# A change to a kernel

A Trainium2 kernel in raw Bass. Each change is traced through the code before it is run; then its result is given, and at the end why.

## The inputs

From the reference program:

~~~python
D_MODEL = 1024
BATCH = 1
SEQ = 512
DEPTH = 2
GRID_W = 64
CTX_LEN = 256
HEAD_DIM = 64
NA_HEADS = 4
NA_WIN_R = 8
NA_WIN_C = 16
NA_QCB = 16
NA_BAND = 32
FNET_GROUPS = 4
FNET_GROUP_DIM = 64
SWA_HEADS = 4
SWA_KV_HEADS = 2
SWA_WINDOW = 128
SWA_BLOCK = 128
HGRN_HEADS = 4
HGRN_DK = 64
HGRN_DV = 64
HGRN_CHUNK = 64
ROPE_THETA = 10000.0
EPS = 1e-6
W_A = NA_HEADS * HEAD_DIM
W_B = FNET_GROUPS * FNET_GROUP_DIM
W_C = SWA_HEADS * HEAD_DIM
W_C_KV = SWA_KV_HEADS * HEAD_DIM
W_DK = HGRN_HEADS * HGRN_DK
W_DV = HGRN_HEADS * HGRN_DV
D_MIX = W_A + W_B + W_C + W_DV
IN_SPLITS = (W_A, W_A, W_A, W_B, W_C, W_C_KV, W_C_KV, W_DK, W_DK, W_DK, W_DV, W_DV)
D_IN = sum(IN_SPLITS)
D_FF = -(-8 * D_MODEL // (3 * 256)) * 256
kernel_name = "hybrid_natten_fnet_swa_hgrn2_dit"
F32 = jnp.float32
_drawn_inputs = setup_inputs
def setup_inputs(seed: int = 0) -> dict:
    key = jax.random.key(seed)
    ks = jax.random.split(key, 20)
    nrm = lambda k, shape, s: jax.random.normal(k, shape, F32) * s
    return {
        'x': nrm(ks[0], (BATCH, SEQ, D_MODEL), 1.0),
        'c': nrm(ks[1], (BATCH, D_MODEL), 1.0),
        'ctx': nrm(ks[2], (BATCH, CTX_LEN, D_MODEL), 1.0),
        'c_ctx': nrm(ks[3], (D_MODEL,), 1.0),
        'w_ada': nrm(ks[4], (DEPTH, D_MODEL, 6 * D_MODEL), 0.5 * D_MODEL ** -0.5),
        'b_ada': nrm(ks[5], (DEPTH, 6 * D_MODEL), 0.02),
        'g_pre_mix': 1.0 + nrm(ks[6], (DEPTH, D_MODEL), 0.1),
        'g_post_mix': 1.0 + nrm(ks[7], (DEPTH, D_MODEL), 0.1),
        'g_pre_ffn': 1.0 + nrm(ks[8], (DEPTH, D_MODEL), 0.1),
        'g_post_ffn': 1.0 + nrm(ks[9], (DEPTH, D_MODEL), 0.1),
        'w_in': nrm(ks[10], (DEPTH, D_MODEL, D_IN), D_MODEL ** -0.5),
        'w_out': nrm(ks[11], (DEPTH, D_MIX, D_MODEL), D_MIX ** -0.5),
        'na_rpb': nrm(ks[12], (DEPTH, NA_HEADS, 2 * NA_WIN_R - 1, 2 * NA_WIN_C - 1), 0.2),
        'w_fnet': nrm(ks[13], (DEPTH, W_B, W_B), W_B ** -0.5),
        'swa_sink': nrm(ks[14], (DEPTH, SWA_HEADS), 1.0),
        'hgrn_lb_logits': nrm(ks[15], (2, DEPTH, W_DK), 1.0),
        'hgrn_norm_g': 1.0 + nrm(ks[16], (DEPTH, W_DV), 0.1),
        'w_ffn_in': nrm(ks[17], (DEPTH, D_MODEL, 2 * D_FF), D_MODEL ** -0.5),
        'w_ffn_out': nrm(ks[18], (DEPTH, D_FF, D_MODEL), D_FF ** -0.5),
    }
def setup_inputs(seed=0):
    import zlib
    import numpy as np
    out = dict(_drawn_inputs(seed))
    spreads = {}
    factors = {'na_rpb': 8.0, 'swa_sink': 8.0, 'hgrn_lb_logits': 3.341}
    for name, (base, spread) in spreads.items():
        noise = np.random.default_rng([zlib.crc32(name.encode()), seed]).standard_normal(out[name].shape)
        drawn = base * np.exp(spread * noise) if base else spread * noise
        out[name] = __import__('jax').numpy.asarray(drawn.astype(out[name].dtype))
    for name, factor in factors.items():
        out[name] = (out[name] * factor).astype(out[name].dtype)
    return out
~~~

## The kernel

This version passes the check below. Parts that the changes do not touch are left out, as marked.

~~~python
from contextlib import ExitStack
import numpy as np
import concourse.bass as bass
from concourse import mybir
from concourse.alu_op_type import AluOpType as ALU
ACT = mybir.ActivationFunctionType
AX_X = mybir.AxisListType.X
F32 = mybir.dt.float32
F32R = mybir.dt.float32r
U8 = mybir.dt.uint8
P = 128
D = 1024
NC = D // P
LAT, CTX = 512, 256
TOK = LAT + CTX
DEPTH = 2
DFF = 2816
GRID_W, ROWS = 64, LAT // 64
HD = 64
EPS = 1e-6
NEG = -1e30
SCALE = HD ** -0.5
KA, VA, KS, VS, FF, FB, IV, QA, UB, QS, QD, GD = 0, 2, 4, 5, 6, 8, 10, 12, 14, 16, 18, 20
N_PROJ, N_PROJ_CTX = 22, 12
FFN_CHUNKS = (8, 8, 6)
N_OUT = NC
SH1, SC1, GT1, SH2, SC2, GT2 = (NC * i for i in range(6))
N_ADA = 6 * NC
ADA_FIRST = (SC1 + NC) // 2
G_PRE_MIX, G_POST_MIX, G_PRE_FFN, G_POST_FFN = range(4)
RPB_W = 64
RPB_PAD = 16
BAND = 32
BAND0 = (0, 8, 24, 32)
LEVELS = 7
KEYS = 640
STREAMS = ((0, LAT, 0), (LAT, TOK, 1))
def tile_counts(layer):
    g = layer * 49
    at = {"proj": g}
    g += N_PROJ // 2
    at["wout"] = g
    g += N_OUT // 2
    for p, kc in enumerate(FFN_CHUNKS):
        at["in", p] = g
        g += kc
        at["out", p] = g
        g += N_OUT // 2
    at["end"] = g
    return at
N_PAIRS = tile_counts(DEPTH - 1)["end"]
def backwards(ap):
    dims = [list(d) for d in ap.ap]
    step, n = dims[-1]
    return bass.AP(ap.tensor, ap.offset + step * (n - 1), dims[:-1] + [[-step, n]])
def attention_plan(kind, layer):
    return [(True, t) for t in range(4)] + ([(False, t) for t in range(2)] if layer < DEPTH - 1 else [])
def hybrid_kernel(nc, xT, cvec, wstream, adaT, badaT, gT, rpb, wf, sink, lbT, hgT, dftL, dftC, dftD, rotm,
                  rope, swamask, namask, lvmask, sqc, out):
    with ExitStack() as ctx:
        def sem(name):
            return ctx.enter_context(nc.semaphore(name))
        top = [(nc.sbuf_base + 63) // 64 * 64]
        ctx.enter_context(nc.sbuf_tensor("arena", [P, 212_600], U8))
        def region(nbytes):
            top[0] += nbytes
            return top[0] - nbytes
        def at(name, shape, dt, base, off=0):
            return nc.alloc_sbuf_tensor_at(name, shape, dt, offset=base + off)
        CH = TOK * 4
        r_x, r_h, r_big, r_f = region(NC * CH), region(2 * NC * CH), region(N_PROJ * CH), region(NC * CH)
        r_w, r_ada, r_cb = region(3 * 2 * D * 4), region(2 * D * 4), region(2 * D * 4)
# ... lines 73 to 81 left out
        tmp = at("tmp", [P, 2, TOK], F32, r_big, 18 * CH)
        lnms = at("lnms", [P, TOK], F32, r_big, 20 * CH)
        rstd = at("rstd", [P, TOK], F32, r_big, 21 * CH)
        f_t = at("f_t", [P, NC, TOK], F32, r_f)
        raw = at("raw", [P, 2, D], F32, r_w)
        w_hi = at("w_hi", [P, 2, NC, P], F32R, r_w, 2 * D * 4)
        w_lo = at("w_lo", [P, 2, NC, P], F32R, r_w, 4 * D * 4)
        ada_0 = [at("ada_0a", [P, 12, D], F32, r_big), at("ada_0b", [P, 4, D], F32, r_f)]
        ada_w = at("ada_w", [P, 2, D], F32, r_ada)
        c_b = at("c_b", [P, 2, D], F32, r_cb)
        small_top = [0]
        def small(name, shape, dt=F32):
            n = int(np.prod(shape[1:])) * (4 if dt == F32 else 1)
            small_top[0] += (n + 31) // 32 * 32
            assert small_top[0] <= 5700
            return at(name, shape, dt, r_sm, small_top[0] - (n + 31) // 32 * 32)
        consts = small("consts", [P, 3, P])
        ones, ident, blockones = consts[:, 0], consts[:, 1], consts[:, 2]
        ada_c = [small(f"ada_c{l}", [P, N_ADA, 2]) for l in range(DEPTH)]
# ... lines 101 to 153 left out
        ps = [ctx.enter_context(nc.psum_tensor(f"ps{i}", [P, 1024], F32)) for i in range(4)]
        ps_out = [ps[3][:, 0:512], ps[3][:, 512:1024]]
        ps_v = ps[2][:, 512:1024]
        raw_ld = [sem(f"raw_loaded{u}") for u in range(2)]
        w_hi_done, w_lo_done = sem("w_hi_done"), sem("w_lo_done")
        blk_done = sem("block_product_done")
        bank_free = [sem(f"block_bank_free{u}") for u in range(2)]
# ... lines 161 to 192 left out
        def by_pair(name):
            return [sem(f"{name}{p}") for p in range(2)]
# ... lines 195 to 202 left out
        TP = [tile_counts(l) for l in range(DEPTH)]
        full = [l < DEPTH - 1 for l in range(DEPTH)]
        width = [TOK if f else LAT for f in full]
        MIXERS = 4
# ... lines 207 to 213 left out
        def totals(p, i, off):
            if i == 0:
                return u_t[:, FF + p, 0:1], 2 * TOK
            return ha[p][:, 0, off:off + 1], TOK
        def turned(rows, m, blocks):
            step, n = rows.ap[1]
            return bass.AP(rows.tensor, rows.offset, [list(rows.ap[0]), [step + m, 2], [2 * m, blocks], [1, m]])
        def first_units(k):
            return ada_0[0][:, 2 * k:2 * k + 2] if k < 6 else ada_0[1][:, 2 * k - 12:2 * k - 10]
        @block.sync
        def _(sp):
            for v in range(2):
                sp.dma_start(c_b[:, v], bass.AP(cvec.tensor, v * D, [[0, P], [1, D]])).then_inc(s_cin, 16)
            for k in range(ADA_FIRST):
                if k == ADA_FIRST // 2 + 1:
                    sp.wait_ge(x_ld[0], 16)
                sp.dma_start(first_units(k), adaT[2 * k:2 * k + 2].rearrange("u p d -> p u d")).then_inc(ada_0_ld[k], 16)
                if k == ADA_FIRST // 2:
                    for u in range(2):
                        sp.dma_start(raw[:, u], wstream[u]).then_inc(raw_ld[u], 16)
            def stream(g0, g1):
                with sp.Fori(g0, g1) as g:
                    for u in range(2):
                        sp.wait_ge(w_lo_done, 2 * g + (u - 1))
                        sp.dma_start(raw[:, u], wstream[2 * g + u]).then_inc(raw_ld[u], 16)
            def mixer_tables(l):
                sp.wait_ge(blk_done, 2 * TP[l]["wout"])
                sp.dma_start(na_m[:], namask).then_inc(na_mask, 16)
                for cb in range(4):
                    if cb == 2:
                        sp.wait_ge(mix_done, MIXERS * l + 1)
                        sp.dma_start(sw_r[:], rotm).then_inc(rope_ld, 16)
                        sp.dma_start(sw_cs[:], rope).then_inc(rope_ld, 16)
                    if cb >= 2:
                        sp.wait_ge(na_bias, 4 * l + cb - 1)
                    for rq in range(ROWS):
                        off = (l * 15 + 7 - rq) * 4 * RPB_W + BAND0[cb] - 16 * cb + RPB_PAD
                        src = bass.AP(rpb.tensor, off, [[1, 16], [RPB_W, 4 * ROWS], [1, BAND]])
                        dst = na_r[16 * rq:16 * rq + 16, cb % 2].rearrange("p (n c) -> p n c", c=BAND)
                        sp.dma_start(dst, src).then_inc(na_ld[cb % 2], 16)
                sp.wait_ge(mix_done, MIXERS * l + 2)
                sp.dma_start(sw_m[:], swamask).then_inc(at_ld, 16)
                sp.dma_start(hmask_f[:], lvmask).then_inc(hg_ld, 16)
            first = 1
            for l in range(DEPTH):
                stream(first, TP[l]["wout"] + 2)
                mixer_tables(l)
                first = TP[l]["wout"] + 2
            stream(first, N_PAIRS)
            outT = out.rearrange("(c p) t -> p c t", p=P)
            for c in range(0, NC, 2):
                sp.wait_ge(x_upd, 2 * DEPTH * NC - NC + c + 2)
                sp.dma_start(outT[:, c:c + 2], x[:, c:c + 2, 0:LAT]).then_inc(s_out, 16)
            sp.wait_ge(s_out, 16 * NC // 2)
        @block.gpsimd
        def _(pool):
            def ada_loads(p0, n):
                with pool.Fori(p0, p0 + n) as q:
                    for u in range(2):
                        pool.wait_ge(ada_done, 4 * q + (2 * u - 1))
                        pool.dma_start(ada_w[:, u], adaT[2 * q + (2 * ADA_FIRST + u)]).then_inc(ada_ld[u], 16)
            chain = [0]
            def link(ins):
                chain[0] += 1
                ins.then_inc(pool_chain, 1)
                pool.wait_ge(pool_chain, chain[0])
            def squares(g0, b0, n, T):
                for b in range(b0, min(b0 + n, N_OUT - 1)):
                    pool.wait_ge(bank_free[b % 2], g0 + b // 2 + 2)
                    f = f_t[:, b, 0:T]
                    link(pool.tensor_tensor(sq[:, 1 if b == 0 else 0, 0:T], f, f, ALU.mult))
                    if b:
                        link(pool.tensor_tensor(sq[:, 1, 0:T], sq[:, 1, 0:T], sq[:, 0, 0:T], ALU.add))
                    if b == N_OUT - 2:
                        pool.sem_inc(sq_sum, 1)
            def hgrn_queries(l):
                T = width[l]
# ... lines 291 to 299 left out
                for i in range(LEVELS):
                    m = 1 << i
                    nq = T // (2 * m)
                    for p in range(2):
# ... lines 304 to 309 left out
                        a = bass.AP(a.tensor, a.offset + rows + 1, [list(a.ap[0]), [-rows - 1, 2], [2, nq], [0, m]])
                        pool.tensor_tensor(q, q, a, ALU.mult).then_inc(hg_q[p], 1)
                    if i:
                        off += TOK // m
# ... lines 314 to 380 left out
        def _(act):
            chain = [0]
            def link(ins):
                chain[0] += 1
                ins.then_inc(act_chain, 1)
                act.wait_ge(act_chain, chain[0])
            def split_hi(g, u):
                act.wait_ge(raw_ld[u], 16 * g + 32)
                act.wait_ge(blk_done, 2 * g + (u + 1))
                act.activation(w_hi[:, u].rearrange("p c n -> p (c n)"), raw[:, u], ACT.Copy).then_inc(w_hi_done, 1)
            def copy_phase(g0, n, dst, b0, T):
                with act.Fori(0, n) as i:
                    for u in range(2):
                        act.wait_ge(blk_done, 2 * i + (2 * g0 + u + 1))
                        act.activation(dst[:, 2 * i + (b0 + u), 0:T], ps[u][:, 0:T], ACT.Copy)\
                           .then_inc(bank_free[u], 1)
                        split_hi(i + g0, u)
            def splits_only(g0, n, last):
                if n - last > 0:
                    with act.Fori(0, n - last) as i:
                        for u in range(2):
                            split_hi(i + g0, u)
            def ffn_in(g0, n, T):
                with act.Fori(0, n) as i:
                    act.wait_ge(blk_done, 2 * i + (2 * g0 + 1))
                    act.wait_ge(bank_free[1], i + (g0 + 1))
                    act.activation(tmp[:, 0, 0:T], ps[0][:, 0:T], ACT.Silu).then_inc(bank_free[0], 1)
                    split_hi(i + g0, 0)
                    split_hi(i + g0, 1)
                    act.wait_ge(bank_free[1], i + (g0 + 2))
                    act.activation(hid_hi[:, i, 0:T], tmp[:, 1, 0:T], ACT.Copy).then_inc(hid_hi_done, 1)
            nsq, nn = [0], [0]
            def mean_square(src, T, ready):
                for c in range(NC):
                    ready(c)
                    if nsq[0] >= 2:
                        act.wait_ge(sq_used, nsq[0] - 1)
                    act.activation(sq[:, c % 2, 0:T], src[:, c, 0:T], ACT.Square).then_inc(sq_ready, 1)
                    nsq[0] += 1
                inverse_root(T)
            def inverse_root(T):
                act.wait_ge(sq_used, nsq[0])
                link(act.activation(lnms[:, 0:T], ps[2][:, 0:T], ACT.Ln, bias=eps_c[:, 0:1], scale=1.0 / D))
                act.activation(rstd[:, 0:T], lnms[:, 0:T], ACT.Exp, scale=-0.5).then_inc(rstd_ready, 1)
            def late_mean_square(T):
                act.activation(lnms[:, 0:T], f_t[:, NC - 1, 0:T], ACT.Square).then_inc(sq_ready, 1)
                nsq[0] += 1
                inverse_root(T)
            def pre_norm(T, ready):
                mean_square(x, T, ready)
                for c in range(NC):
                    for lo, hi, v in STREAMS[:2 if T == TOK else 1]:
                        act.wait_ge(scaled, nn[0] + 1)
                        nn[0] += 1
                        act.activation(h_hi[:, c, lo:hi], tmp[:, c % 2, lo:hi], ACT.Identity,
                                       bias=col_sh[:, c, v:v + 1]).then_inc(hhi_ready, 1)
            def attention(kind, l):
                tiles = attention_plan(kind, l)
                u0 = unit0[kind, l]
                U = 4 * len(tiles)
# ... lines 441 to 444 left out
                for s in range(U + 2):
                    if s >= 2:
# ... lines 447 to 449 left out
                        if u0 + v >= 2:
                            act.wait_ge(at_pv, u0 + v - 1)
                        act.activation(pt_sb[:, v % 2, 0:n], ps[2][:, 0:n], ACT.Copy).then_inc(at_tc, 1)
                    if s < U:
                        n = (384 if kind == "swa" else 256) * tiles[s // 4][0] + 256
# ... lines 455 to 471 left out
            for l in range(DEPTH):
# ... lines 473 to 484 left out
                for j in range(T // P):
                    act.wait_ge(fn_a, sum(width[:l]) // P + j + 1)
                    act.activation(fn_ab[:, j], ps[j % 2][:, 0:512], ACT.Copy).then_inc(fn_abe, 1)
                for blk in (QD, QD + 1, GD, GD + 1):
                    act.activation(u_t[:, blk, 0:T], u_t[:, blk, 0:T], ACT.Silu)
# ... lines 490 to 498 left out
                for p in range(2):
                    for d in range(2):
                        act.wait_ge(hg_kt[p], 2 * l + d + 1)
                        act.activation(hkt[p][:, d], ps[2 * p + d][:, 0:TOK], ACT.Copy).then_inc(hg_ktc[p], 1)
                for p in range(2):
                    act.wait_ge(hg_o[p], l + 1)
# ... lines 505 to 511 left out
                for c in range(NC):
                    act.activation(h_hi[:, c, 0:T], f_t[:, c, 0:T], ACT.Copy).then_inc(hhi_ready, 1)
                copy_phase(tp["wout"], N_OUT // 2, f_t, 0, T)
                act.wait_ge(bank_free[0], tp["wout"] + N_OUT // 2 + 1)
                act.wait_ge(bank_free[1], tp["wout"] + N_OUT // 2 + 1)
                late_mean_square(T)
                pre_norm(T, lambda c: act.wait_ge(x_upd, 2 * l * NC + c + 1))
                for p, kc in enumerate(FFN_CHUNKS):
                    ffn_in(tp["in", p], kc, T)
                    if p == 0:
                        copy_phase(tp["out", p], N_OUT // 2, f_t, 0, T)
                    else:
                        last = l == DEPTH - 1 and p == len(FFN_CHUNKS) - 1
                        splits_only(tp["out", p], N_OUT // 2, last)
                act.wait_ge(bank_free[0], tp["end"] + 1)
                act.wait_ge(bank_free[1], tp["end"] + 1)
                late_mean_square(T)
        @block.tensor
        def _(pe):
            def passes(u, k, rhs_hi, rhs_lo, kc, T):
                for w, r, first, last in ((w_hi, rhs_hi, k == 0, False), (w_hi, rhs_lo, False, False),
                                          (w_lo, rhs_hi, False, k == kc - 1)):
                    for lo, hi, _ in STREAMS[:2 if T == TOK else 1]:
                        mm = pe.matmul(ps[u][:, lo:hi], w[:, u, k], r[:, k, lo:hi], start=first, stop=last)
                return mm
            def product_phase(g0, n, rhs_hi, rhs_lo, kc, T, ready=None):
                if ready:
                    for u in range(2):
                        pe.wait_ge(w_lo_done, 2 * g0 + u + 1)
                        pe.wait_ge(bank_free[u], g0 + 1)
                    for k in range(kc):
                        ready(k)
                        for u in range(2):
                            mm = passes(u, k, rhs_hi, rhs_lo, kc, T)
                            if k == kc - 1:
                                mm.then_inc(blk_done, 1)
                with pe.Fori(1 if ready else 0, n) as i:
                    for u in range(2):
                        pe.wait_ge(w_lo_done, 2 * i + (2 * g0 + u + 1))
                        pe.wait_ge(bank_free[u], i + (g0 + 1))
                        for k in range(kc):
                            mm = passes(u, k, rhs_hi, rhs_lo, kc, T)
                        mm.then_inc(blk_done, 1)
            nsq = [0]
            def mean_square(T):
                for c in range(NC):
                    pe.wait_ge(sq_ready, nsq[0] + 1)
                    for lo, hi, _ in STREAMS[:2 if T == TOK else 1]:
                        mm = pe.matmul(ps[2][:, lo:hi], ones, sq[:, c % 2, lo:hi], start=c == 0, stop=c == NC - 1)
                    mm.then_inc(sq_used, 1)
                    nsq[0] += 1
            late = [0]
            def late_mean_square(T):
                late[0] += 1
                for j, (ready, count, src) in enumerate(((sq_sum, late[0], sq[:, 1]), (sq_ready, nsq[0] + 1, lnms))):
                    pe.wait_ge(ready, count)
                    for lo, hi, _ in STREAMS[:2 if T == TOK else 1]:
                        mm = pe.matmul(ps[2][:, lo:hi], ones, src[:, lo:hi], start=j == 0, stop=j == 1)
                mm.then_inc(sq_used, 1)
                nsq[0] += 1
            def fourier(l):
                T = width[l]
# ... lines 574 to 598 left out
            def attention(kind, l):
                tiles = attention_plan(kind, l)
                u0, t0 = unit0[kind, l], tile0[kind, l]
                U = 4 * len(tiles)
                L = 384 if kind == "swa" else 256
                def queries(t, h):
                    lat, i = tiles[t]
                    if kind == "na":
                        return na_q[:, i % 2, h // 2, h % 2] if lat else na_qc[:, h // 2, h % 2, P * i:P * i + P]
                    o = P * i if lat else LAT + P * i
                    return qz[:, h % 2, h // 2, o:o + P]
# ... lines 610 to 628 left out
                def transposes(v):
                    n = L * tiles[v // 4][0] + 256
                    pe.wait_ge(at_q, u0 + v + 1)
                    if u0 + v >= 1:
                        pe.wait_ge(at_tc, u0 + v)
                    for j in range(n // P):
                        o = KEYS - n + P * j
                        mm = pe.transpose(ps[2][:, P * j:P * j + P], p_sb[:, v % 3, o:o + P], ident)
                    mm.then_inc(at_t, 1)
# ... lines 638 to 658 left out
                def band_v(i):
                    pe.wait_ge(na_st, 5 * l + i + 2)
                    pe.wait_ge(nv_c, 5 * l + i + 1)
                    for j in range(2):
                        for p in range(2):
                            mm = pe.transpose(ps_v[:, 256 * j + P * p:256 * j + P * p + P],
                                              na_vs[:, i % 2, p, P * j:P * j + P], ident)
                    mm.then_inc(nv_t, 1)
# ... lines 667 to 695 left out
            def level_products(p, i, T):
                m = 1 << i
                for c in range(T // P):
                    for e in range(2):
                        for j in range(2):
                            r = slice(64 * j, 64 * j + 64)
                            q = hq[p][r, e, P * c:P * c + P].rearrange("p (n two m) -> p n two m", two=2, m=m)[:, :, e]
                            o = e * T // 2 + 64 * c
                            mm = pe.matmul(ps[2 * p + j][:, o:o + 64].rearrange("p (n m) -> p n m", m=m),
                                           hk[p][r, 1 - e, P * c:P * c + P], q, start=True, stop=True)
                return mm
            def hgrn(l):
                T = width[l]
# ... lines 709 to 764 left out
            def chunks_split(parts):
                base = hh[0]
                hh[0] += NC * parts
                return lambda k: pe.wait_ge(hlo_ready, base + (k + 1) * parts)
            for l in range(DEPTH):
                tp, T = TP[l], width[l]
# ... lines 771 to 779 left out
                for u in range(2):
                    pe.wait_ge(bank_free[u], tp["wout"] + 1)
                fourier(l)
                attention("na", l)
# ... lines 784 to 796 left out
        def _(dve):
            chain = [0]
            def link(ins):
                chain[0] += 1
                ins.then_inc(dve_chain, 1)
                dve.wait_ge(dve_chain, chain[0])
            def split_lo(g, u):
                dve.wait_ge(w_hi_done, 2 * g + (u + 3))
                dve.tensor_tensor(w_lo[:, u].rearrange("p c n -> p (c n)"), raw[:, u],
                                  w_hi[:, u].rearrange("p c n -> p (c n)").bitcast(F32), ALU.subtract)\
                   .then_inc(w_lo_done, 1)
            def ada_pair(q, l, ql):
                dve.wait_ge(ada_copied, q + 1)
                for u in range(2):
                    dve.wait_ge(ada_ld[u], 16 * q + 16)
                    for v in range(2):
                        dve.wait_ge(ada_done, 4 * q + (2 * u + v + 1))
                        dve.tensor_tensor_reduce(ps[3][:], ada_w[:, u], c_b[:, v], 1.0, 0.0, ALU.mult, ALU.add,
                                                 ada_t[:, u, v:v + 1]).then_inc(ada_done, 1)
                dve.wait_ge(ada_done, 4 * q + 5)
                dst = ada_c[l][:].rearrange("p n v -> p (n v)")[:, bass.ds(4 * ql, 4)]
                dve.tensor_copy(dst, ada_t[:].rearrange("p u v -> p (u v)")).then_inc(ada_copied, 1)
            def lo_phase(g0, n, ada=None, add=False, T=TOK, last=False):
                def body(i, split):
                    for u in range(2):
                        if add:
                            dve.wait_ge(blk_done, 2 * i + (2 * g0 + u + 1))
                            dst = f_t[:, 2 * i + u, 0:T]
                            dve.tensor_tensor(dst, dst, ps[u][:, 0:T], ALU.add).then_inc(bank_free[u], 1)
                        if split:
                            split_lo(i + g0, u)
                    if ada:
                        ada_pair(i + ada[0], ada[1], i + ada[2])
                with dve.Fori(0, n - last) as i:
                    body(i, True)
                if last:
                    body(n - 1, False)
            def ffn_in(g0, q0, n, T, ada=None):
                with dve.Fori(0, n) as i:
                    split_lo(i + g0, 0)
                    dve.wait_ge(blk_done, 2 * i + (2 * g0 + 2))
                    dve.wait_ge(bank_free[0], i + (g0 + 2))
                    dve.wait_ge(hid_lo_done, i + (q0 + 1))
                    dve.wait_ge(hid_hi_done, i + (q0 + 1))
                    dve.tensor_tensor(tmp[:, 1, 0:T], tmp[:, 0, 0:T], ps[1][:, 0:T], ALU.mult)\
                       .then_inc(bank_free[1], 1)
                    split_lo(i + g0, 1)
                    dve.wait_ge(hid_hi_done, i + (q0 + 2))
                    dve.tensor_tensor(hid_lo[:, i, 0:T], tmp[:, 1, 0:T], hid_hi[:, i, 0:T].bitcast(F32),
                                      ALU.subtract).then_inc(hid_lo_done, 1)
                    if ada:
                        ada_pair(i + ada[0], ada[1], i + ada[2])
            def cols(l, chunk0, dst):
                b = bada[:, l, chunk0:chunk0 + NC].unsqueeze(2).to_broadcast([P, NC, 2])
                link(dve.tensor_tensor(dst[:], ada_c[l][:, chunk0:chunk0 + NC], b, ALU.add))
            def gain(l, which):
                return gcol[:, l, which].unsqueeze(2).to_broadcast([P, NC, 2])
            nrs, nhi, nlo, nm, nx = [0], [0], [0], [0], [0]
            def pre_norm(l, sh, sc, g, T):
# ... lines 856 to 861 left out
                for c in range(NC + 1):
                    if c >= 2:
                        dve.wait_ge(hlo_ready, nlo[0])
                    if c < NC:
                        for lo, hi, v in st:
                            dve.scalar_tensor_tensor(tmp[:, c % 2, lo:hi], x[:, c, lo:hi], col_gs[:, c, v:v + 1],
                                                     rstd[:, lo:hi], ALU.mult, ALU.mult).then_inc(scaled, 1)
                    if c:
                        for lo, hi, v in st:
# ... lines 871 to 873 left out
                            dve.scalar_tensor_tensor(h_lo[:, c - 1, lo:hi], tmp[:, (c - 1) % 2, lo:hi],
                                                     col_sh[:, c - 1, v:v + 1], h_hi[:, c - 1, lo:hi].bitcast(F32),
                                                     ALU.add, ALU.subtract).then_inc(hlo_ready, 1)
                dve.wait_ge(hlo_ready, nlo[0])
            def post_norm(l, gt, g, T):
                cols(l, gt, col_gg)
                link(dve.tensor_tensor(col_gg[:], col_gg[:], gain(l, g), ALU.mult))
                nrs[0] += 1
                dve.wait_ge(rstd_ready, nrs[0])
                st = STREAMS[:2 if T == TOK else 1]
                for c in range(NC + 1):
                    if c < NC:
                        for lo, hi, v in st:
                            dve.scalar_tensor_tensor(f_t[:, c, lo:hi], f_t[:, c, lo:hi], col_gg[:, c, v:v + 1],
                                                     rstd[:, lo:hi], ALU.mult, ALU.mult).then_inc(pn_m, 1)
                    if c:
                        dve.wait_ge(pn_m, nm[0] + c * len(st))
                        dve.tensor_tensor(x[:, c - 1, 0:T], x[:, c - 1, 0:T], f_t[:, c - 1, 0:T], ALU.add)\
                           .then_inc(x_upd, 1)
                nm[0] += NC * len(st)
                nx[0] += NC
                dve.wait_ge(x_upd, nx[0])
            def attention(kind, l):
                tiles = attention_plan(kind, l)
                u0, t0 = unit0[kind, l], tile0[kind, l]
                U = 4 * len(tiles)
                L = 384 if kind == "swa" else 256
                f0 = 0 if kind == "na" else 4
                def band_bias(cb):
                    if cb >= 2:
                        dve.wait_ge(at_n, u0 + 4 * (cb - 1))
                    dve.wait_ge(na_ld[cb % 2], 16 * ROWS * (2 * l + cb // 2 + 1))
                    for h in range(4):
                        v = na_b[:, 4 * (cb % 2) + h].rearrange("p (r c) -> p r c", c=BAND)
                        m = na_m[:, cb].unsqueeze(1).to_broadcast([P, ROWS, BAND])
                        r = na_r[:, cb % 2].rearrange("p (r h c) -> p r h c", r=ROWS, h=4)[:, :, h]
                        ins = dve.scalar_tensor_tensor(v, r, 1.0 / SCALE, m, ALU.mult, ALU.add)
                    ins.then_inc(na_bias, 1)
                    dve.wait_ge(na_bias, 4 * l + cb + 1)
# ... lines 913 to 938 left out
                def normalise(v):
                    n = L * tiles[v // 4][0] + 256
                    dve.wait_ge(at_p, u0 + v + 1)
                    if u0 + v:
                        dve.wait_ge(at_q, u0 + v)
                    link(dve.reciprocal(rinv[:], sums[:, v % 4:v % 4 + 1]))
                    p = p_sb[:, v % 3, KEYS - n:KEYS]
                    dve.tensor_scalar(p, p, rinv[:], None, ALU.mult).then_inc(at_q, 1)
# ... lines 947 to 997 left out
            def hgrn(l):
                T = width[l]
# ... lines 1000 to 1069 left out
            def gate_bounds():
                dve.tensor_scalar(sink8[:], sinks[:], 1.0 / SCALE, None, ALU.mult)
                link(dve.tensor_tensor(lb[:], lbc[:, :, 0], lbc[:, :, 1], ALU.max))
                for j in range(2):
                    ins = dve.tensor_tensor(lbt[:, j], lbc[:, :, j], lb[:], ALU.subtract)
                ins.then_inc(consts_done, 1)
                dve.wait_ge(consts_done, 3)
                link(dve.tensor_tensor(lb1[:], lbt[:, 0], lbt[:, 1], ALU.add))
                link(dve.reciprocal(lb1[:], lb1[:]))
                link(dve.tensor_tensor(lb[:], lbt[:, 1], lb1[:], ALU.mult))
                link(dve.tensor_tensor(lb1[:], lbt[:, 0], lb1[:], ALU.mult))
# ... lines 1081 to 1092 left out
            for u in range(2):
                dve.wait_ge(w_hi_done, u + 1)
                dve.tensor_tensor(w_lo[:, u].rearrange("p c n -> p (c n)"), raw[:, u],
                                  w_hi[:, u].rearrange("p c n -> p (c n)").bitcast(F32), ALU.subtract)\
                   .then_inc(w_lo_done, 1)
            dve.wait_ge(s_in, 16 * 6)
            for k in range(2):
                dve.wait_ge(x_ld[k], 16)
            dve.wait_ge(ada_0_done, 4 * ADA_FIRST)
            for l in range(DEPTH):
# ... lines 1103 to 1110 left out
                for u in range(2):
                    dve.wait_ge(bank_free[u], tp["wout"] + 1)
                for b in range(2):
                    dve.wait_ge(fn_t, 2 * l + b + 1)
# ... lines 1115 to 1122 left out
                for c in range(NC):
# ... lines 1124 to 1126 left out
                    dve.tensor_tensor(h_lo[:, c, 0:T], f_t[:, c, 0:T], h_hi[:, c, 0:T].bitcast(F32),
                                      ALU.subtract).then_inc(hlo_ready, 1)
                lo_phase(tp["wout"], N_OUT // 2, ada=(12, 0, 20) if l == 0 else None)
                if l == 0:
# ... lines 1131 to 1133 left out
                for p, kc in enumerate(FFN_CHUNKS):
                    a = (16 + 12 * p, 1, 12 * p) if l == 0 and p < 2 else None
                    ffn_in(tp["in", p], l * 22 + sum(FFN_CHUNKS[:p]), kc, T, a)
                    a = (24 + 12 * p, 1, 12 * p + 8) if l == 0 and p < 2 else None
                    lo_phase(tp["out", p], N_OUT // 2, ada=a, add=p > 0, T=T,
                             last=l == DEPTH - 1 and p == len(FFN_CHUNKS) - 1)
                post_norm(l, GT2, G_POST_FFN, T)
ORDER = ((4, 5, 0, 1, 2, 3), (5, 4, 3, 2, 1, 0))
def _tile(w):
    t = np.zeros((P, NC, P), w.dtype)
    t[:, :w.shape[0] // P] = w.reshape(-1, P, P).transpose(1, 0, 2)
    return t.reshape(P, NC * P)
# ... lines 1146 to 1154 left out
        for kc in FFN_CHUNKS:
# ... lines 1156 to 1163 left out
    def dft(n):
        a = 2 * np.pi * (np.outer(np.arange(n), np.arange(n)) % n) / n
        t = np.stack([np.cos(a), -np.sin(a)], 1) / np.sqrt(n * HD)
        return t.reshape(n // P, P, 2, n).transpose(1, 0, 2, 3).astype(f)
# ... lines 1168 to 1171 left out
    first = d % 32 < 16
# ... lines 1173 to 1197 left out
def kernel(x, c, ctx, c_ctx, w_ada, b_ada, g_pre_mix, g_post_mix, g_pre_ffn, g_post_ffn, w_in, w_out, na_rpb, w_fnet,
# ... lines 1199 to 1218 left out
    args = {k: nc.dram_tensor(f"in_{k}", arrays[f"in_{k}"].shape, mybir.dt.from_np(arrays[f"in_{k}"].dtype),
                              kind="ExternalInput").ap() for k in a}
    out = nc.dram_tensor("out_xT", (D, LAT), F32, kind="ExternalOutput").ap()
# ... lines 1222 to 1225 left out
~~~

## The check

Each version is built for the chip and then run in the instruction-level simulator with its race detector on. The run must end, and the outputs must be finite and agree with the reference within bounds. A version can fail by a data race, a semaphore race, a deadlock, NaN or inf, wrong values, a read of memory that it has not written, or a refusal by the build. The simulator fills memory that was never written with NaN and refuses most reads of bytes that still belong to an earlier tile.

## Change 1, to the kernel above

~~~diff
--- before.py
+++ after.py
@@ -23,6 +23,7 @@
 KA, VA, KS, VS, FF, FB, IV, QA, UB, QS, QD, GD = 0, 2, 4, 5, 6, 8, 10, 12, 14, 16, 18, 20
 N_PROJ, N_PROJ_CTX = 22, 12
 FFN_CHUNKS = (8, 8, 6)
+RING = 3
 N_OUT = NC
 SH1, SC1, GT1, SH2, SC2, GT2 = (NC * i for i in range(6))
 N_ADA = 6 * NC
@@ -35,6 +36,7 @@
 LEVELS = 7
 KEYS = 640
 STREAMS = ((0, LAT, 0), (LAT, TOK, 1))
+HALF = TOK // 2
 def tile_counts(layer):
     g = layer * 49
     at = {"proj": g}
@@ -49,10 +51,17 @@
     at["end"] = g
     return at
 N_PAIRS = tile_counts(DEPTH - 1)["end"]
+N_TILES = 2 * N_PAIRS
 def backwards(ap):
     dims = [list(d) for d in ap.ap]
     step, n = dims[-1]
     return bass.AP(ap.tensor, ap.offset + step * (n - 1), dims[:-1] + [[-step, n]])
+def pieces(T):
+    return ((0, HALF, 0), (HALF, TOK, 512)) if T == TOK else ((0, LAT, 0),)
+def product_of(bank, T):
+    return bank[:].rearrange("p (b t) -> p b t", b=2)[:, :, 0:HALF] if T == TOK else bank[:, 0:LAT]
+def as_product(row, T):
+    return row.rearrange("p (b t) -> p b t", b=2) if T == TOK else row
 def attention_plan(kind, layer):
     return [(True, t) for t in range(4)] + ([(False, t) for t in range(2)] if layer < DEPTH - 1 else [])
 def hybrid_kernel(nc, xT, cvec, wstream, adaT, badaT, gT, rpb, wf, sink, lbT, hgT, dftL, dftC, dftD, rotm,
@@ -83,9 +92,9 @@
         lnms = at("lnms", [P, TOK], F32, r_big, 20 * CH)
         rstd = at("rstd", [P, TOK], F32, r_big, 21 * CH)
         f_t = at("f_t", [P, NC, TOK], F32, r_f)
-        raw = at("raw", [P, 2, D], F32, r_w)
-        w_hi = at("w_hi", [P, 2, NC, P], F32R, r_w, 2 * D * 4)
-        w_lo = at("w_lo", [P, 2, NC, P], F32R, r_w, 4 * D * 4)
+        raw = at("raw", [P, RING, D], F32, r_w)
+        w_lo = at("w_lo", [P, RING, NC, P], F32R, r_w)
+        w_hi = at("w_hi", [P, RING, NC, P], F32R, r_w, RING * D * 4)
         ada_0 = [at("ada_0a", [P, 12, D], F32, r_big), at("ada_0b", [P, 4, D], F32, r_f)]
         ada_w = at("ada_w", [P, 2, D], F32, r_ada)
         c_b = at("c_b", [P, 2, D], F32, r_cb)
@@ -154,7 +163,7 @@
         ps = [ctx.enter_context(nc.psum_tensor(f"ps{i}", [P, 1024], F32)) for i in range(4)]
         ps_out = [ps[3][:, 0:512], ps[3][:, 512:1024]]
         ps_v = ps[2][:, 512:1024]
-        raw_ld = [sem(f"raw_loaded{u}") for u in range(2)]
+        raw_ld = [sem(f"raw_loaded{u}") for u in range(RING)]
         w_hi_done, w_lo_done = sem("w_hi_done"), sem("w_lo_done")
         blk_done = sem("block_product_done")
         bank_free = [sem(f"block_bank_free{u}") for u in range(2)]
@@ -229,13 +238,12 @@
                     sp.wait_ge(x_ld[0], 16)
                 sp.dma_start(first_units(k), adaT[2 * k:2 * k + 2].rearrange("u p d -> p u d")).then_inc(ada_0_ld[k], 16)
                 if k == ADA_FIRST // 2:
-                    for u in range(2):
+                    for u in range(RING):
                         sp.dma_start(raw[:, u], wstream[u]).then_inc(raw_ld[u], 16)
-            def stream(g0, g1):
-                with sp.Fori(g0, g1) as g:
-                    for u in range(2):
-                        sp.wait_ge(w_lo_done, 2 * g + (u - 1))
-                        sp.dma_start(raw[:, u], wstream[2 * g + u]).then_inc(raw_ld[u], 16)
+            def stream(k0, k1):
+                for k in range(k0, k1):
+                    sp.wait_ge(blk_done, k - RING + 1)
+                    sp.dma_start(raw[:, k % RING], wstream[k]).then_inc(raw_ld[k % RING], 16)
             def mixer_tables(l):
                 sp.wait_ge(blk_done, 2 * TP[l]["wout"])
                 sp.dma_start(na_m[:], namask).then_inc(na_mask, 16)
@@ -254,12 +262,12 @@
                 sp.wait_ge(mix_done, MIXERS * l + 2)
                 sp.dma_start(sw_m[:], swamask).then_inc(at_ld, 16)
                 sp.dma_start(hmask_f[:], lvmask).then_inc(hg_ld, 16)
-            first = 1
+            first = RING
             for l in range(DEPTH):
-                stream(first, TP[l]["wout"] + 2)
+                stream(first, 2 * TP[l]["wout"] + RING)
                 mixer_tables(l)
-                first = TP[l]["wout"] + 2
-            stream(first, N_PAIRS)
+                first = 2 * TP[l]["wout"] + RING
+            stream(first, N_TILES)
             outT = out.rearrange("(c p) t -> p c t", p=P)
             for c in range(0, NC, 2):
                 sp.wait_ge(x_upd, 2 * DEPTH * NC - NC + c + 2)
@@ -268,7 +276,7 @@
         @block.gpsimd
         def _(pool):
             def ada_loads(p0, n):
-                with pool.Fori(p0, p0 + n) as q:
+                for q in range(p0, p0 + n):
                     for u in range(2):
                         pool.wait_ge(ada_done, 4 * q + (2 * u - 1))
                         pool.dma_start(ada_w[:, u], adaT[2 * q + (2 * ADA_FIRST + u)]).then_inc(ada_ld[u], 16)
@@ -384,29 +392,30 @@
                 chain[0] += 1
                 ins.then_inc(act_chain, 1)
                 act.wait_ge(act_chain, chain[0])
-            def split_hi(g, u):
-                act.wait_ge(raw_ld[u], 16 * g + 32)
-                act.wait_ge(blk_done, 2 * g + (u + 1))
-                act.activation(w_hi[:, u].rearrange("p c n -> p (c n)"), raw[:, u], ACT.Copy).then_inc(w_hi_done, 1)
+            def split_hi(k):
+                if k < N_TILES:
+                    act.wait_ge(raw_ld[k % RING], 16 * (k // RING + 1))
+                    act.activation(w_hi[:, k % RING].rearrange("p c n -> p (c n)"), raw[:, k % RING], ACT.Copy)\
+                       .then_inc(w_hi_done, 1)
             def copy_phase(g0, n, dst, b0, T):
-                with act.Fori(0, n) as i:
-                    for u in range(2):
-                        act.wait_ge(blk_done, 2 * i + (2 * g0 + u + 1))
-                        act.activation(dst[:, 2 * i + (b0 + u), 0:T], ps[u][:, 0:T], ACT.Copy)\
-                           .then_inc(bank_free[u], 1)
-                        split_hi(i + g0, u)
-            def splits_only(g0, n, last):
-                if n - last > 0:
-                    with act.Fori(0, n - last) as i:
-                        for u in range(2):
-                            split_hi(i + g0, u)
+                for b in range(2 * n):
+                    k = 2 * g0 + b
+                    split_hi(k + 2)
+                    act.wait_ge(blk_done, k + 1)
+                    act.activation(as_product(dst[:, b0 + b, 0:T], T), product_of(ps[b % 2], T), ACT.Copy)\
+                       .then_inc(bank_free[b % 2], 1)
+            def splits_only(g0, n):
+                for b in range(2 * n):
+                    split_hi(2 * g0 + b + 2)
             def ffn_in(g0, n, T):
-                with act.Fori(0, n) as i:
-                    act.wait_ge(blk_done, 2 * i + (2 * g0 + 1))
+                for i in range(n):
+                    k = 2 * (g0 + i)
+                    split_hi(k + 2)
+                    act.wait_ge(blk_done, k + 1)
                     act.wait_ge(bank_free[1], i + (g0 + 1))
-                    act.activation(tmp[:, 0, 0:T], ps[0][:, 0:T], ACT.Silu).then_inc(bank_free[0], 1)
-                    split_hi(i + g0, 0)
-                    split_hi(i + g0, 1)
+                    act.activation(as_product(tmp[:, 0, 0:T], T), product_of(ps[0], T), ACT.Silu)\
+                       .then_inc(bank_free[0], 1)
+                    split_hi(k + 3)
                     act.wait_ge(bank_free[1], i + (g0 + 2))
                     act.activation(hid_hi[:, i, 0:T], tmp[:, 1, 0:T], ACT.Copy).then_inc(hid_hi_done, 1)
             nsq, nn = [0], [0]
@@ -521,18 +530,18 @@
                     if p == 0:
                         copy_phase(tp["out", p], N_OUT // 2, f_t, 0, T)
                     else:
-                        last = l == DEPTH - 1 and p == len(FFN_CHUNKS) - 1
-                        splits_only(tp["out", p], N_OUT // 2, last)
+                        splits_only(tp["out", p], N_OUT // 2)
                 act.wait_ge(bank_free[0], tp["end"] + 1)
                 act.wait_ge(bank_free[1], tp["end"] + 1)
                 late_mean_square(T)
         @block.tensor
         def _(pe):
-            def passes(u, k, rhs_hi, rhs_lo, kc, T):
+            def passes(tile, k, rhs_hi, rhs_lo, kc, T):
+                u, slot = tile % 2, tile % RING
                 for w, r, first, last in ((w_hi, rhs_hi, k == 0, False), (w_hi, rhs_lo, False, False),
                                           (w_lo, rhs_hi, False, k == kc - 1)):
-                    for lo, hi, _ in STREAMS[:2 if T == TOK else 1]:
-                        mm = pe.matmul(ps[u][:, lo:hi], w[:, u, k], r[:, k, lo:hi], start=first, stop=last)
+                    for lo, hi, at in pieces(T):
+                        mm = pe.matmul(ps[u][:, at:at + hi - lo], w[:, slot, k], r[:, k, lo:hi], start=first, stop=last)
                 return mm
             def product_phase(g0, n, rhs_hi, rhs_lo, kc, T, ready=None):
                 if ready:
@@ -542,16 +551,15 @@
                     for k in range(kc):
                         ready(k)
                         for u in range(2):
-                            mm = passes(u, k, rhs_hi, rhs_lo, kc, T)
+                            mm = passes(2 * g0 + u, k, rhs_hi, rhs_lo, kc, T)
                             if k == kc - 1:
                                 mm.then_inc(blk_done, 1)
-                with pe.Fori(1 if ready else 0, n) as i:
-                    for u in range(2):
-                        pe.wait_ge(w_lo_done, 2 * i + (2 * g0 + u + 1))
-                        pe.wait_ge(bank_free[u], i + (g0 + 1))
-                        for k in range(kc):
-                            mm = passes(u, k, rhs_hi, rhs_lo, kc, T)
-                        mm.then_inc(blk_done, 1)
+                for b in range(2 if ready else 0, 2 * n):
+                    pe.wait_ge(w_lo_done, 2 * g0 + b + 1)
+                    pe.wait_ge(bank_free[b % 2], b // 2 + (g0 + 1))
+                    for k in range(kc):
+                        mm = passes(2 * g0 + b, k, rhs_hi, rhs_lo, kc, T)
+                    mm.then_inc(blk_done, 1)
             nsq = [0]
             def mean_square(T):
                 for c in range(NC):
@@ -800,11 +808,12 @@
                 chain[0] += 1
                 ins.then_inc(dve_chain, 1)
                 dve.wait_ge(dve_chain, chain[0])
-            def split_lo(g, u):
-                dve.wait_ge(w_hi_done, 2 * g + (u + 3))
-                dve.tensor_tensor(w_lo[:, u].rearrange("p c n -> p (c n)"), raw[:, u],
-                                  w_hi[:, u].rearrange("p c n -> p (c n)").bitcast(F32), ALU.subtract)\
-                   .then_inc(w_lo_done, 1)
+            def split_lo(k):
+                if k < N_TILES:
+                    dve.wait_ge(w_hi_done, k + 1)
+                    dve.tensor_tensor(w_lo[:, k % RING].rearrange("p c n -> p (c n)"), raw[:, k % RING],
+                                      w_hi[:, k % RING].rearrange("p c n -> p (c n)").bitcast(F32), ALU.subtract)\
+                       .then_inc(w_lo_done, 1)
             def ada_pair(q, l, ql):
                 dve.wait_ge(ada_copied, q + 1)
                 for u in range(2):
@@ -814,33 +823,31 @@
                         dve.tensor_tensor_reduce(ps[3][:], ada_w[:, u], c_b[:, v], 1.0, 0.0, ALU.mult, ALU.add,
                                                  ada_t[:, u, v:v + 1]).then_inc(ada_done, 1)
                 dve.wait_ge(ada_done, 4 * q + 5)
-                dst = ada_c[l][:].rearrange("p n v -> p (n v)")[:, bass.ds(4 * ql, 4)]
+                dst = ada_c[l][:].rearrange("p n v -> p (n v)")[:, 4 * ql:4 * ql + 4]
                 dve.tensor_copy(dst, ada_t[:].rearrange("p u v -> p (u v)")).then_inc(ada_copied, 1)
-            def lo_phase(g0, n, ada=None, add=False, T=TOK, last=False):
-                def body(i, split):
+            def lo_phase(g0, n, ada=None, add=False, T=TOK):
+                for i in range(n):
                     for u in range(2):
+                        k = 2 * (g0 + i) + u
+                        split_lo(k + 2)
                         if add:
-                            dve.wait_ge(blk_done, 2 * i + (2 * g0 + u + 1))
+                            dve.wait_ge(blk_done, k + 1)
                             dst = f_t[:, 2 * i + u, 0:T]
-                            dve.tensor_tensor(dst, dst, ps[u][:, 0:T], ALU.add).then_inc(bank_free[u], 1)
-                        if split:
-                            split_lo(i + g0, u)
+                            dve.tensor_tensor(as_product(dst, T), as_product(dst, T), product_of(ps[u], T), ALU.add)\
+                               .then_inc(bank_free[u], 1)
                     if ada:
                         ada_pair(i + ada[0], ada[1], i + ada[2])
-                with dve.Fori(0, n - last) as i:
-                    body(i, True)
-                if last:
-                    body(n - 1, False)
             def ffn_in(g0, q0, n, T, ada=None):
-                with dve.Fori(0, n) as i:
-                    split_lo(i + g0, 0)
-                    dve.wait_ge(blk_done, 2 * i + (2 * g0 + 2))
+                for i in range(n):
+                    k = 2 * (g0 + i)
+                    split_lo(k + 2)
+                    dve.wait_ge(blk_done, k + 2)
                     dve.wait_ge(bank_free[0], i + (g0 + 2))
                     dve.wait_ge(hid_lo_done, i + (q0 + 1))
                     dve.wait_ge(hid_hi_done, i + (q0 + 1))
-                    dve.tensor_tensor(tmp[:, 1, 0:T], tmp[:, 0, 0:T], ps[1][:, 0:T], ALU.mult)\
-                       .then_inc(bank_free[1], 1)
-                    split_lo(i + g0, 1)
+                    dve.tensor_tensor(as_product(tmp[:, 1, 0:T], T), as_product(tmp[:, 0, 0:T], T), product_of(ps[1], T),
+                                      ALU.mult).then_inc(bank_free[1], 1)
+                    split_lo(k + 3)
                     dve.wait_ge(hid_hi_done, i + (q0 + 2))
                     dve.tensor_tensor(hid_lo[:, i, 0:T], tmp[:, 1, 0:T], hid_hi[:, i, 0:T].bitcast(F32),
                                       ALU.subtract).then_inc(hid_lo_done, 1)
@@ -1135,8 +1142,7 @@
                     a = (16 + 12 * p, 1, 12 * p) if l == 0 and p < 2 else None
                     ffn_in(tp["in", p], l * 22 + sum(FFN_CHUNKS[:p]), kc, T, a)
                     a = (24 + 12 * p, 1, 12 * p + 8) if l == 0 and p < 2 else None
-                    lo_phase(tp["out", p], N_OUT // 2, ada=a, add=p > 0, T=T,
-                             last=l == DEPTH - 1 and p == len(FFN_CHUNKS) - 1)
+                    lo_phase(tp["out", p], N_OUT // 2, ada=a, add=p > 0, T=T)
                 post_norm(l, GT2, G_POST_FFN, T)
 ORDER = ((4, 5, 0, 1, 2, 3), (5, 4, 3, 2, 1, 0))
 def _tile(w):
~~~

### Trace

1. The hunks, in order.
 - Constants `RING = 3`, `HALF = 384`, `N_TILES = 2 * N_PAIRS`.
 - Helpers `pieces`, `product_of`, `as_product` for a 384+384 split of a product over two PSUM banks.
 - `raw`, `w_lo`, `w_hi` get three slots; `w_lo` shares the base `r_w` with `raw`.
 - `raw_ld` has three semaphores; SP preloads three tiles; `stream` counts tiles and waits on `blk_done`.
 - `ada_loads` is unrolled in Python.
 - ACT: `split_hi(k)`, `copy_phase`, `splits_only`, `ffn_in`; the split's own `blk_done` wait goes.
 - PE: `passes` takes a tile number; `product_phase` is unrolled.
 - DVE: `split_lo(k)`, `lo_phase`, `ffn_in`; the `last` argument goes; the `ada_c` index becomes a static slice.

2. Space. `raw` and `w_lo` both cover 3*4096 = 12288 bytes from `r_w`; `w_hi` covers the next 12288. The sum is 24576 = `region(3 * 2 * D * 4)`. It fits exactly, with `w_hi` clear of the shared half.

3. Can `w_lo` over `raw` destroy data still needed? For tile k, slot k%3, ACT reads `raw` and increments `w_hi_done`. DVE waits `w_hi_done >= k+1`, then reads `raw` and `w_hi` and writes `w_lo` at the address of the `raw` operand. Both are 4-byte elements with unit step, so each output lands on its own input. A `tensor_tensor` has no 2-port mode by the Trainium skill's VectorE page, so the half-way second port that endangers overlaps is absent. No later reader wants `raw`: ACT's read finished before the count k+1.

4. Reload of a slot. Load k waits `blk_done >= k - RING + 1`. k=3: count 1, product 0 finished. k=100: count 98, products 0..97 finished, 97 being the slot's last tenant. k=195: 193, the same relation. Product k-3 waited for its `w_lo_done`, so DVE's reads of `raw` and `w_hi` are also over. The DMA therefore follows PE, DVE and ACT on that slot.

5. The removed wait: ACT used to wait on `blk_done` before writing `w_hi`. Is the write now loose? ACT waits `raw_ld[k % RING] >= 16 * (k // RING + 1)`; k=3 gives 32 on semaphore 0, k=195 gives 1056 on semaphore 0. Reaching that needs load k, issued only after product k-3. The chain PE to SP to DMA to ACT replaces the wait. Two loads of one slot are never in flight together, since product k-3 needed load k-3 complete; the DMA page's warning about shared semaphores does not bite.

6. Start. Preload covers tiles 0, 1, 2 and `stream` starts at `first = RING`. DVE's printed opening splits tiles 0 and 1 with `w_hi_done >= u + 1`. The ACT opening is in left-out lines. The first `split_lo(2)` waits 3, and the ACT copy phase makes `split_hi(2)`. Tile 2's data is in `raw[:, 2]` under a name the preload wrote.

7. Is there a circular wait in a copy phase? ACT for tile k first does `split_hi(k+2)`; load k+2 needs `blk_done >= k`, so product k-1. Product k-1 needs `bank_free` from the copy of k-3 and `w_lo` of k-1, both earlier. Then ACT waits for product k, whose bank was freed by copy k-2. It advances.

8. FFN input, pair k, k+1. ACT splits k+2 (needs product k-1), runs Silu on product k, splits k+3 (needs product k), then waits for DVE's multiply. DVE splits k+2, waits `blk_done >= k+2`, multiplies, splits k+3. Product k+1 needs `w_lo` of k+1, made in the previous pair as its `k+3`. Neither queue waits on something behind itself. The multiply still follows `bank_free[0] >= i + g0 + 2`, and Silu still follows `bank_free[1] >= i + g0 + 1`, so `tmp` keeps its order.

9. Phase joints. Each phase over tiles a..b splits a+2..b+2, so the next begins with its first two ready. At `wout` of layer 0, `g` = 11: `stream(3, 25)` loads tiles to 24, the last waiting `blk_done >= 22`, which the projection supplies. The mixer then needs no tile. `split_hi(24)` opens the copy phase and tile 24 is loaded. SP resumes at 25 with count 23. At the end `N_TILES` = 196: the last phase asks for 196 and 197, and both `k < N_TILES` guards skip them on both engines.

10. The interleaved first pair: products 2g0 and 2g0+1 use slots (2g0)%3 and (2g0+1)%3, distinct, with both `w_lo_done` waits taken first. The second piece, columns 384 to 768, mixes the two streams of `h`; `chunks_split` waits `(k + 1) * parts`. The callers are left out; with `parts` of two for a TOK `pre_norm`, both streams are complete.

11. PSUM. Each `ps` tensor is 4 KiB, two banks. Pieces write 0..383 and 512..895, each within one bank, and the `start` of each clears only its own bank. `product_of` reads the view [P, 2, 512] cut to 384; `as_product` gives [P, 2, 384]; the order of tokens matches. T = 512 stays whole. The printed consumers of block products, `copy_phase`, `ffn_in` and the adding `lo_phase`, are all converted. `ps[2]` norm sums use STREAMS for writes and plain 0:T for reads, untouched. The local name `at` in `passes` shadows the allocator only there.

12. Adding phases: DVE waits `blk_done >= k+1` and adds into `f_t`. ACT's earlier copy into `f_t` is behind `bank_free`, which PE had waited for. Pool's `squares` thresholds on `bank_free` keep their values, since one increment per tile remains.

13. Unrolled `ada_loads`: with q=0, u=0 the wait is now a literal -1, where a loop expression stood before. Its call is left out, so whether q starts at 0 is not printed, and the Trainium skill does not say how a negative literal is handled. `ada_pair` at q=0 waits 1, so a preset exists; a comparison with -1 is met at once if it is taken. This remains a small doubt. The slice `4 * ql:4 * ql + 4` equals the old dynamic one.

14. Weighing. No traced path has an unordered access or a cycle. The riskiest new access is the DMA into `raw` where PE reads `w_lo`; `sp.wait_ge(blk_done, k - RING + 1)` closes it. The residual doubts are the negative literal and the unseen callers. The forecast is a pass.

Verdict before the run: it passes the check (chance of passing: 83 in 100).

### Result

The version passed the check.

## Why change 1 passed

A near version read memory that it had not written, or went out of bounds:

~~~text
RuntimeError: Attempt to read data for psum tensor ps0 (id: 1) accessed memory that's partially uninitialized
~~~

From that version to this one:

~~~diff
--- before.py
+++ after.py
@@ -403,5 +403,6 @@
                     split_hi(k + 2)
                     act.wait_ge(blk_done, k + 1)
-                    act.activation(dst[:, b0 + b, 0:T], ps[b % 2][:, 0:T], ACT.Copy).then_inc(bank_free[b % 2], 1)
+                    act.activation(as_product(dst[:, b0 + b, 0:T], T), product_of(ps[b % 2], T), ACT.Copy)\
+                       .then_inc(bank_free[b % 2], 1)
             def splits_only(g0, n):
                 for b in range(2 * n):
@@ -413,5 +414,6 @@
                     act.wait_ge(blk_done, k + 1)
                     act.wait_ge(bank_free[1], i + (g0 + 1))
-                    act.activation(tmp[:, 0, 0:T], ps[0][:, 0:T], ACT.Silu).then_inc(bank_free[0], 1)
+                    act.activation(as_product(tmp[:, 0, 0:T], T), product_of(ps[0], T), ACT.Silu)\
+                       .then_inc(bank_free[0], 1)
                     split_hi(k + 3)
                     act.wait_ge(bank_free[1], i + (g0 + 2))
@@ -832,5 +834,6 @@
                             dve.wait_ge(blk_done, k + 1)
                             dst = f_t[:, 2 * i + u, 0:T]
-                            dve.tensor_tensor(dst, dst, ps[u][:, 0:T], ALU.add).then_inc(bank_free[u], 1)
+                            dve.tensor_tensor(as_product(dst, T), as_product(dst, T), product_of(ps[u], T), ALU.add)\
+                               .then_inc(bank_free[u], 1)
                     if ada:
                         ada_pair(i + ada[0], ada[1], i + ada[2])
@@ -843,6 +846,6 @@
                     dve.wait_ge(hid_lo_done, i + (q0 + 1))
                     dve.wait_ge(hid_hi_done, i + (q0 + 1))
-                    dve.tensor_tensor(tmp[:, 1, 0:T], tmp[:, 0, 0:T], ps[1][:, 0:T], ALU.mult)\
-                       .then_inc(bank_free[1], 1)
+                    dve.tensor_tensor(as_product(tmp[:, 1, 0:T], T), as_product(tmp[:, 0, 0:T], T), product_of(ps[1], T),
+                                      ALU.mult).then_inc(bank_free[1], 1)
                     split_lo(k + 3)
                     dve.wait_ge(hid_hi_done, i + (q0 + 2))
~~~

The most fragile point is where the block products lie. `pieces(TOK)` writes columns 0..383 and 512..895 of a `ps` tensor, so 384..511 get nothing from a product. `product_of` reads [P, 2, 384] from those two ranges. `as_product` gives the SBUF side the same shape, and tokens 384..767 come from 512..895 in order.

The near version kept PE's new layout but read `ps[b % 2][:, 0:T]` and its three siblings flat. At T = 768 that takes in 128 unwritten columns and shifts the second half. The message names `ps0` as "partially uninitialized", which fits. The reader is likely the first full-width `copy_phase` on bank tensor 0; the message does not name the instruction. The rule applied is the check's ban on reading unwritten memory. At T = 512 both forms are the same.

The 384-column pieces also respect the PSUM page's limit of one bank per matmul, and each `start` clears only its own bank.

The ring holds by another line. `w_lo` overlays `raw`, but DVE writes each element where it read it. `sp.wait_ge(blk_done, k - RING + 1)` delays the reload until product k-3, the slot's last reader, is done. ACT's `raw_ld` wait inherits that order, replacing its removed `blk_done` wait.

The trace in hindsight. Step 11 decided it: it set the write columns against `product_of` and found every printed consumer converted, the very lines the near version lacks. Steps 3, 4 and 5 closed the overlay and the reload; 4's counts recompute (k=100 waits 98, k=195 waits 193), as do 5's 32 and 1056. 

Step 6 rested on the left-out ACT opening, step 10 on the left-out callers of `product_phase`, and step 13 on a left-out `ada_loads` call. The pass settles for the simulator that those parts fit. If that call starts at q = 0, it also settles that a literal wait of -1 is accepted there; nothing of this is settled for a chip (not run).

To carry over. When a matmul output is re-split over PSUM banks with a gap, check every reader of that tensor for the same split, column by column. When a loaded tile is overlaid by its derived tile, check that the reload waits for the last reader of the derived tile.
